# A change to a kernel

A Trainium2 kernel in Tile. Each change is traced through the code before it is run; then its result is given, and at the end why.

## The inputs

From the reference program:

~~~python
D_MODEL = 1024
BATCH = 1
SEQ = 256
DEPTH = 2
GRID_W = 64
HEAD_DIM = 64
A_HEADS = 8
A_KV_HEADS = 2
A_GROUPS = A_HEADS // A_KV_HEADS
Q_BLOCK = 128
ROPE_THETA = 10000.0
POOL_WINDOWS = (2, 4, 8, 16)
POOL_GROUP = 128
POOL_WIDTH = POOL_GROUP * len(POOL_WINDOWS)
C_HEADS = 8
NA_ROWS = 8
NA_COLS = 16
A_Q = A_HEADS * HEAD_DIM
A_KV = A_KV_HEADS * HEAD_DIM
C_W = C_HEADS * HEAD_DIM
N_BRANCH = 3
BRANCH_WIDTH = 512
IN_WIDTHS = (A_Q, A_KV, A_KV, POOL_WIDTH, C_W, C_W, C_W, N_BRANCH * D_MODEL)
D_IN = sum(IN_WIDTHS)
D_FF = 2816
CONV_W = 3
EPS = 1e-6
kernel_name = "hybrid_gated_axial_pool_natten_encoder"
_drawn_inputs = setup_inputs
def setup_inputs(seed: int = 0) -> dict:
    key = jax.random.key(seed)
    ks = jax.random.split(key, 20)
    n = lambda k, shape, s: jax.random.normal(k, shape, jnp.float32) * s
    L, D = DEPTH, D_MODEL
    return {
        "x": n(ks[0], (BATCH, SEQ, D), 1.0),
        "norm_mix_pre": 1.0 + n(ks[1], (L, D), 0.1),
        "norm_mix_post": 1.0 + n(ks[2], (L, D), 0.1),
        "norm_ffn_pre": 1.0 + n(ks[3], (L, D), 0.1),
        "norm_ffn_post": 1.0 + n(ks[4], (L, D), 0.1),
        "w_in": n(ks[5], (L, D, D_IN), D ** -0.5),
        "b_gate": n(ks[6], (L, N_BRANCH * D), 0.1),
        "qk_norm_q": 1.0 + n(ks[7], (L, HEAD_DIM), 0.1),
        "qk_norm_k": 1.0 + n(ks[8], (L, HEAD_DIM), 0.1),
        "w_pool": n(ks[9], (L, len(POOL_WINDOWS), POOL_GROUP, POOL_GROUP), POOL_GROUP ** -0.5),
        "pool_scale": 1.0 + n(ks[10], (L, POOL_WIDTH), 0.1),
        "rpb": n(ks[11], (L, C_HEADS, 2 * NA_ROWS - 1, 2 * NA_COLS - 1), 0.5),
        "w_branch": n(ks[12], (L, N_BRANCH, BRANCH_WIDTH, D), BRANCH_WIDTH ** -0.5),
        "w_out": n(ks[13], (L, D, D), D ** -0.5),
        "w_up": n(ks[14], (L, D, 2 * D_FF), D ** -0.5),
        "conv_w": n(ks[15], (L, CONV_W, 2 * D_FF), CONV_W ** -0.5),
        "conv_b": n(ks[16], (L, 2 * D_FF), 0.01),
        "w_down": n(ks[17], (L, D_FF, D), D_FF ** -0.5),
    }
def setup_inputs(seed=0):
    import zlib
    import numpy as np
    out = dict(_drawn_inputs(seed))
    spreads = {}
    factors = {'qk_norm_q': 4.442, 'qk_norm_k': 4.386, 'conv_b': 4.959}
    for name, (base, spread) in spreads.items():
        noise = np.random.default_rng([zlib.crc32(name.encode()), seed]).standard_normal(out[name].shape)
        drawn = base * np.exp(spread * noise) if base else spread * noise
        out[name] = __import__('jax').numpy.asarray(drawn.astype(out[name].dtype))
    for name, factor in factors.items():
        out[name] = (out[name] * factor).astype(out[name].dtype)
    return out
~~~

## The kernel

This version passes the check below.

~~~python
from contextlib import ExitStack
import numpy as np
import concourse.bass as bass
import concourse.tile as tile
from concourse import mybir
from concourse._compat import with_exitstack
from concourse.masks import make_identity
FT = mybir.dt.float32
FR = mybir.dt.float32r
AF = mybir.ActivationFunctionType
OP = mybir.AluOpType
AX = mybir.AxisListType
PSUM = bass.MemoryType.PSUM
D = 1024
S = 256
L = 2
HD = 64
NF = 22
EPS = 1e-6
CH = 1024
PN, LATER = 5, 100
NRAW, NSPL = 5, 6
NY = 20
TAIL_O, TAIL_D, LAG = 5, 6, 3
URGENT = 400
X1 = 4
P1, A0 = 3, 1
def chunk_list():
    out = []
    for l in range(L):
        def wide(name, i, c0, n):
            per = CH // n
            for k in range(0, 8, per):
                out.append((name, l, i, k, per, c0, n))
        wide("w_in", 0, 512, 256)
        wide("w_in", 0, 0, 512)
        for f in range(4):
            wide("w_in", 0, 768 + 128 * f, 128)
        for f in range(8):
            wide("w_in", 0, 1280 + 128 * f, 128)
        wide("w_in", 0, 2304, 512)
        for i in (1, 0, 2):
            for d in range(8):
                if d % 2 == 0:
                    out.append(("w_branch", l, i, 0, 4, 128 * d, 256))
                wide("w_in", 0, 2816 + 1024 * i + 128 * d, 128)
                if i == 2 and 1 <= d <= 8 - TAIL_O:
                    out.append(("w_out", l, 0, d - 1, 1, 0, 1024))
        for d in range(8 - TAIL_O, 8):
            out.append(("w_out", l, 0, d, 1, 0, 1024))
        wide("w_up", 0, 0, 256)
        wide("w_up", 0, 128 * NF, 256)
        for f in range(2, NF):
            wide("w_up", 0, 128 * f, 128)
            wide("w_up", 0, 128 * (NF + f), 128)
            if 0 <= f - LAG < NF - TAIL_D:
                out.append(("w_down", l, 0, f - LAG, 1, 0, 1024))
        for f in range(NF - TAIL_D, NF):
            out.append(("w_down", l, 0, f, 1, 0, 1024))
    return out
CHUNKS = chunk_list()
@with_exitstack
def encoder(ctx: ExitStack, tc: tile.TileContext, x, norms, wall, bgate, gqk, wpool, pscale,
            rpbt, convp, rope, inv, out):
    nc = tc.nc
    pe, act, dve, pool = nc.tensor, nc.scalar, nc.vector, nc.gpsimd
    const = ctx.enter_context(tc.tile_pool(name="const", bufs=1))
    sb = ctx.enter_context(tc.tile_pool(name="sb", bufs=1))
    ps = ctx.enter_context(tc.tile_pool(name="ps", bufs=1, space=PSUM))
    def psbank():
        return ps.tile([128, 512], FT, name="ps", bufs=8)
    def big():
        return sb.tile([128, 1088], FT, name="big", bufs=4)
    def ytile():
        return sb.tile([128, 256], FR, name="y", bufs=NY)
    def w2():
        return sb.tile([128, 512], FT, name="w2", bufs=6)
    def w1():
        return sb.tile([128, 256], FT, name="w1", bufs=6)
    def st(n=1):
        return sb.tile([128, 16], FT, name="st", bufs=16)[:, :n]
    xs = [const.tile([128, D], FT, name=f"x{t}") for t in range(2)]
    def brow(ap, n, parts=128):
        return bass.AP(tensor=ap.tensor, offset=ap.offset, ap=[[0, parts], [1, n]])
    def halves(a):
        return [a[:, :512], a[:, 512:]]
    gv = {}
    def load_g(kind, l):
        g = sb.tile([128, D], FT, name="gpre" if kind % 2 == 0 else "gpost", bufs=1)
        nc.sync.dma_start(g, brow(norms[kind, l], D))
        gv[kind, l] = g
    for h in range(2):
        nc.sync.dma_start(halves(xs[0])[h], halves(x[:128])[h])
    load_g(0, 0)
    ident = const.tile([128, 128], FT, name="ident")
    make_identity(nc, ident)
    mhalf = const.tile([128, 16], FT, name="mhalf")
    dve.memset(mhalf, -0.5)
    bg = const.tile([128, L, 24], FT, name="bg")
    ropec = const.tile([128, 2, 2, HD], FT, name="ropec")
    psc = const.tile([128, L, 4], FT, name="psc")
    cvp = const.tile([128, L, 2 * NF, 4], FT, name="cvp")
    invc = const.tile([128, 4, S], FT, name="invc")
    def load_consts():
        nc.sync.dma_start(bg, bgate)
        nc.sync.dma_start(psc, pscale)
        nc.sync.dma_start(cvp, convp)
        nc.sync.dma_start(invc.rearrange("p a b -> p (a b)"), brow(inv, 4 * S))
    raw, hi, lo = {}, {}, {}
    cur = {"dma": 0, "lo": 0, "used": 0}
    def feed_dma(upto=len(CHUNKS)):
        while cur["dma"] < upto and cur["dma"] < cur["lo"] + NRAW:
            c = cur["dma"]
            raw[c] = sb.tile([128, CH], FT, name="raw", bufs=NRAW)
            nc.sync.dma_start(raw[c], wall[c])
            cur["dma"] += 1
    def split(c, h):
        if h == 0:
            hi[c] = sb.tile([128, CH], FR, name="hi", bufs=NSPL)
            lo[c] = sb.tile([128, CH], FR, name="lo", bufs=NSPL)
        z = slice(h * CH // 2, (h + 1) * CH // 2)
        act.activation(hi[c][:, z], raw[c][:, z], AF.Copy)
        (pool if c % PN == 1 else dve).tensor_tensor(lo[c][:, z], raw[c][:, z], hi[c][:, z], op=OP.subtract)
        if h == 1:
            del raw[c]
            cur["lo"] += 1
            feed_dma()
    def feed(upto=len(CHUNKS)):
        at = tc.cur_priority
        tc.cur_priority = at + LATER
        while cur["lo"] < upto and cur["lo"] < min(cur["used"] + NSPL, cur["dma"]):
            c = cur["lo"]
            for h in range(2):
                split(c, h)
        tc.cur_priority = at
    nxt = {"c": 0}
    def take(name, n=1):
        got = []
        for _ in range(n):
            c = nxt["c"]
            assert CHUNKS[c][0] == name, (CHUNKS[c], name)
            w = CHUNKS[c][6]
            got.append((hi[c].rearrange("p (k n) -> p k n", n=w), lo[c].rearrange("p (k n) -> p k n", n=w)))
            nxt["c"] += 1
        return got
    def done(n=1):
        for c in range(cur["used"], cur["used"] + n):
            del lo[c], hi[c]
        cur["used"] += n
    def mm3(o, a, b, first, last):
        pe.matmul(o, a[0], b[0], start=first, stop=False)
        pe.matmul(o, a[0], b[1], start=False, stop=False)
        pe.matmul(o, a[1], b[0], start=False, stop=last)
    def split_from(o_hi, o_lo, src, scale=None):
        if scale is None:
            a = act.activation(o_hi, src, AF.Copy)
            b = dve.tensor_tensor(o_lo, src, o_hi, op=OP.subtract)
        else:
            a = act.activation(o_hi, src, AF.Copy, scale=scale)
            b = dve.scalar_tensor_tensor(o_lo, src, scale, o_hi.bitcast(FT), op0=OP.mult, op1=OP.subtract)
        return a, b
    hT, par = {}, {}
    def rstd(v, width=1):
        r = st(width)
        pool.tensor_tensor(r, v, mhalf[:, :width], op=OP.pow)
        return r
    def rms(aps):
        parts = st(2)
        for i, a in enumerate(aps):
            junk = w2()
            act.activation(junk, a, AF.Square, scale=D ** -0.5, accum_out=parts[:, i:i + 1])
        v = st()
        dve.tensor_scalar(v, parts[:, 0:1], parts[:, 1:2], EPS, op0=OP.add, op1=OP.add)
        return rstd(v)
    def new_h():
        hT["hi"] = sb.tile([128, 8, S], FR, name="hThi", bufs=1)
        hT["lo"] = sb.tile([128, 8, S], FR, name="hTlo", bufs=1)
    def urgent():
        return tc.high_priority(offset=URGENT)
    def norm_h(t, g):
        with urgent():
            r = rms(halves(xs[t]))
            xn = big()
            for h in range(2):
                c = slice(512 * h, 512 * h + 512)
                par["xn"] = dve.scalar_tensor_tensor(xn[:, c], xs[t][:, c], r, g[:, c], op0=OP.mult, op1=OP.mult)
        yield
        for h in range(2):
            p = psbank()
            for k in range(4):
                pe.transpose(p[:, 128 * k:128 * k + 128], xn[:, 512 * h + 128 * k:512 * h + 128 * k + 128], ident)
            o = [hT[z][:, 4 * h:4 * h + 4, t * 128:(t + 1) * 128] for z in ("hi", "lo")]
            with urgent():
                par["hi"], par["lo"] = split_from(o[0], o[1], p.rearrange("p (k n) -> p k n", k=4))
            yield
    def residual(t, banks, g):
        with urgent():
            r = rms(banks)
            mg = big()
            for h in range(2):
                dve.tensor_tensor(mg[:, 512 * h:512 * h + 512], banks[h], g[:, 512 * h:512 * h + 512], op=OP.mult)
            for h in range(2):
                c = slice(512 * h, 512 * h + 512)
                dve.scalar_tensor_tensor(xs[t][:, c], mg[:, c], r, xs[t][:, c], op0=OP.mult, op1=OP.add)
    def final(t, banks, g):
        residual(t, banks, g)
        yield
        for h in range(2):
            nc.sync.dma_start(halves(out[t * 128:t * 128 + 128])[h], halves(xs[t])[h])
    def boundary(t, banks, g, gn):
        residual(t, banks, g)
        yield from norm_h(t, gn)
    def kx(k, t):
        return [hT[z][:, k, t * 128:(t + 1) * 128] for z in ("hi", "lo")]
    def kall(k):
        return [hT[z][:, k, :] for z in ("hi", "lo")]
    def drive(g, n=1):
        for _ in range(n):
            next(g, None)
    def wstat(o, name, mid=None):
        (w,) = take(name)
        for k in range(8):
            if k == 4 and mid is not None:
                drive(mid)
            mm3(o, [w[0][:, k], w[1][:, k]], kall(k), k == 0, k == 7)
        done()
    def load_qk(l):
        gq = sb.tile([128, 4, HD], FT, name="gq", bufs=1)
        for j in range(2):
            nc.sync.dma_start(gq[:, j], brow(gqk[j, l], HD))
        rt = sb.tile([128, 2, 2, 2, HD], FT, name="rt", bufs=1)
        par["qk", l] = gq, rt
    def load_layer(l):
        wp = sb.tile([128, 4, 128], FT, name="wp", bufs=1)
        nc.sync.dma_start(wp, wpool[:, l])
        tab = sb.tile([128, 8, 2, 128], FT, name="rpbt", bufs=1)
        nc.sync.dma_start(tab, rpbt[l])
        par[l] = tab, wp
    def rope_tables(l):
        gq, rt = par["qk", l]
        for j in range(2):
            gsw = gq[:, 2 + j].rearrange("p (a b c) -> p a b c", a=2, b=2)
            gin = gq[:, j].rearrange("p (a b c) -> p a b c", a=2, b=2)
            for b in range(2):
                pool.tensor_copy(gsw[:, :, b], gin[:, :, 1 - b])
            for t in range(2):
                pool.tensor_tensor(rt[:, j, t, 0], ropec[:, t, 0], gq[:, j], op=OP.mult)
                pool.tensor_tensor(rt[:, j, t, 1], ropec[:, t, 1], gq[:, 2 + j], op=OP.mult)
    new_h()
    entry = [norm_h(t, gv[0, 0]) for t in range(2)]
    drive(entry[0])
    feed_dma(X1)
    for h in range(2):
        nc.sync.dma_start(halves(xs[1])[h], halves(x[128:])[h])
    feed_dma()
    with tc.issue_after(par["xn"].ins):
        split(0, 0)
    drive(entry[0])
    with tc.issue_after(par["hi"].ins), tc.issue_after(par["lo"].ins):
        split(0, 1)
    drive(entry[0])
    with tc.issue_after(par["hi"].ins), tc.issue_after(par["lo"].ins):
        feed(X1)
        drive(entry[1])
        feed(4)
    nc.sync.dma_start(ropec, rope)
    load_qk(0)
    feed()
    for l in range(L):
        gq, rt = par["qk", l]
        vA = sb.tile([128, 2, 128], FT, name="vA", bufs=1)
        q2 = [sb.tile([128, 4, S], FR, name="q2", bufs=2) for _ in range(2)]
        k2 = [sb.tile([128, S], FR, name="k2", bufs=2) for _ in range(2)]
        klo = sb.tile([128, S], FR, name="klo", bufs=1)
        halves64 = ((0, slice(0, 64), slice(64, 128)), (1, slice(64, 128), slice(0, 64)))
        def prep_a(t):
            with urgent():
                act.activation(vA[:, t], kvb[t][:, 128:256], AF.Copy)
                sq = big()
                act.activation(sq[:, 512:640], kvb[t][:, :128], AF.Square)
                act.activation(sq[:, :512], qb[t], AF.Square)
                ss = st(10)
                dve.tensor_reduce(ss, sq[:, :640].rearrange("p (h d) -> p h d", d=HD), axis=AX.X, op=OP.add)
                v = st(10)
                dve.tensor_scalar(v[:, :8], ss[:, :8], HD * EPS, None, op0=OP.add)
                dve.tensor_scalar(v[:, 8:], ss[:, 8:], 1.0 / HD, EPS, op0=OP.mult, op1=OP.add)
                r = rstd(v, 10)
                qn = big()
                for src, c0, n in ((qb[t], 0, 8), (kvb[t], 8, 2)):
                    dve.tensor_tensor(qn[:, c0 * HD:(c0 + n) * HD].rearrange("p (h d) -> p h d", d=HD),
                                      src[:, :n * HD].rearrange("p (h d) -> p h d", d=HD),
                                      r[:, c0:c0 + n, None].to_broadcast([128, n, HD]), op=OP.mult)
                r2 = big()
                r1 = sq
                for j, (c0, n) in enumerate(((0, 8), (8, 2))):
                    v = qn[:, c0 * HD:(c0 + n) * HD]
                    pool.tensor_tensor(r1[:, c0 * HD:(c0 + n) * HD].rearrange("p (h d) -> p h d", d=HD),
                                       v.rearrange("p (h d) -> p h d", d=HD),
                                       rt[:, j, t, 0][:, None, :].to_broadcast([128, n, HD]), op=OP.mult)
                    v5 = v.rearrange("p (h a b c) -> p h a b c", a=2, b=2, c=16)
                    o5 = r2[:, c0 * HD:(c0 + n) * HD].rearrange("p (h a b c) -> p h a b c", a=2, b=2, c=16)
                    t5 = rt[:, j, t, 1].rearrange("p (a b c) -> p a b c", a=2, b=2)
                    for b in range(2):
                        dve.tensor_tensor(o5[:, :, :, b], v5[:, :, :, 1 - b],
                                          t5[:, None, :, b].to_broadcast([128, n, 2, 16]), op=OP.mult)
                ro = qn
                dve.tensor_tensor(ro[:, :512].rearrange("p (i s d) -> p s i d", i=4, s=2),
                                  r1[:, :512].rearrange("p (s i d) -> p s i d", i=4, s=2),
                                  r2[:, :512].rearrange("p (s i d) -> p s i d", i=4, s=2), op=OP.add)
                dve.tensor_tensor(ro[:, 512:640], r1[:, 512:640], r2[:, 512:640], op=OP.add)
            yield
            p, p2 = psbank(), psbank()
            for i in range(4):
                pe.transpose(p[:, 128 * i:128 * i + 128], ro[:, 128 * i:128 * i + 128], ident)
            pe.transpose(p2[:, :128], ro[:, 512:640], ident)
            cs = slice(t * 128, (t + 1) * 128)
            with urgent():
                for s, r, z in halves64:
                    act.activation(k2[s][r, cs], p2[r, :128], AF.Copy)
                    act.activation(k2[s][z, cs], p2[r, :128], AF.Copy)
                    dve.tensor_tensor(klo[r, cs], p2[r, :128], k2[s][r, cs], op=OP.subtract)
                p = p.rearrange("p (i n) -> p i n", i=4)
                for s, r, z in halves64:
                    act.activation(q2[s][r, :, cs], p[r], AF.Copy)
                    dve.tensor_tensor(q2[s][z, :, cs], p[r], q2[s][r, :, cs], op=OP.subtract)
            yield
        ws = take("w_in", 6)
        kvb, qb = [None, None], [None, None]
        preps = [prep_a(0), prep_a(1)]
        for t in range(2):
            kvb[t], qb[t] = psbank(), psbank()
            for k in range(8):
                w = ws[k // 4]
                mm3(kvb[t][:, :256], kx(k, t), [w[0][:, k % 4], w[1][:, k % 4]], k == 0, k == 7)
                if t == 1 and k % 4 == 3:
                    done()
                    feed()
            for k in range(8):
                w = ws[2 + k // 2]
                mm3(qb[t], kx(k, t), [w[0][:, k % 2], w[1][:, k % 2]], k == 0, k == 7)
                if k % 2 == 1:
                    if t == 1:
                        done()
                        feed()
            if t == 0:
                drive(entry[1], 2)
                if l == 0:
                    rope_tables(0)
            drive(preps[t])
        if l == 0:
            load_consts()
        load_layer(l)
        tab, wp = par[l]
        load_g(1, l)
        load_g(2, l)
        yA, yB, yC = {}, {}, {}
        cq = sb.tile([128, 4, S], FT, name="cq", bufs=1)
        ck = sb.tile([128, 4, S], FT, name="ck", bufs=1)
        vb = sb.tile([128, 4, 512], FT, name="vb", bufs=1)
        WS = (0, 32, 96, 128)
        class AttA:
            P, PT, sp = {}, {}, {}
            def scores(self, h):
                s, i = h // 4, h % 4
                r = slice(64 * s, 64 * s + 64)
                p = psbank()
                p3 = p.rearrange("p (t n) -> p t n", t=2)
                for t in range(2):
                    cs = slice(t * 128, (t + 1) * 128)
                    pe.matmul(p3[:, t], q2[s][:, i, cs], k2[s], start=True, stop=False)
                    pe.matmul(p3[:, t], q2[s][r, i, cs], klo[r, :], start=False, stop=True)
                nm = st(2)
                dve.tensor_reduce(nm, p3, axis=AX.X, op=OP.max, negate=True)
                e = w2().rearrange("p (t n) -> p t n", t=2)
                sm = st(2)
                for t in range(2):
                    act.activation(e[:, t], p3[:, t], AF.Exp, bias=nm[:, t:t + 1], accum_out=sm[:, t:t + 1])
                self.P[h] = (e, sm)
            def scale(self, h):
                e, sm = self.P[h]
                rc = st(2)
                dve.reciprocal(rc, sm)
                for t in range(2):
                    dve.tensor_scalar(e[:, t], e[:, t], rc[:, t:t + 1], None, op0=OP.mult)
            def turn(self, h):
                e, _ = self.P.pop(h)
                p = psbank()
                p3 = p.rearrange("p (k n) -> p k n", k=2)
                for k in range(2):
                    for t in range(2):
                        pe.transpose(p3[:, k, t * 128:(t + 1) * 128], e[:, t, k * 128:(k + 1) * 128], ident)
                self.PT[h] = w2().rearrange("p (k n) -> p k n", k=2)
                act.activation(self.PT[h], p3, AF.Copy)
            def pv(self, j):
                p = psbank()
                for k in range(2):
                    for h in (2 * j, 2 * j + 1):
                        s = h // 4
                        o = 64 * (h % 2)
                        pe.matmul(p[o:o + 64, :S], vA[:, k, s * HD:(s + 1) * HD], self.PT[h][:, k], start=k == 0, stop=k == 1)
                yA[j] = (ytile(), ytile())
                split_from(yA[j][0], yA[j][1], p[:, :S])
        class AttC:
            P, PT = {}, {}
            def scores(self, h):
                i = h // 2
                r = slice(64 * (h % 2), 64 * (h % 2) + 64)
                p = psbank()
                p3 = p[:, :256].rearrange("p (t n) -> p t n", t=2)
                for b in range(4):
                    o = 64 * (b % 2)
                    pe.matmul(p3[o:o + 64, b // 2], cq[r, i, 64 * b:64 * b + 64], ck[r, i, WS[b]:WS[b] + 128],
                              start=True, stop=True)
                e = w1().rearrange("p (t n) -> p t n", t=2)
                mx, nm, sm = st(2), st(2), st(2)
                for t in range(2):
                    dve.tensor_tensor_reduce(e[:, t], p3[:, t], tab[:, h, t], op0=OP.add, op1=OP.max, scale=1.0,
                                             scalar=-3.0e38, accum_out=mx[:, t:t + 1])
                dve.tensor_scalar(nm, mx, -1.0, None, op0=OP.mult)
                for t in range(2):
                    act.activation(e[:, t], e[:, t], AF.Exp, bias=nm[:, t:t + 1], accum_out=sm[:, t:t + 1])
                self.P[h] = (e, sm)
            def scale(self, h):
                e, sm = self.P[h]
                rc = st(2)
                dve.reciprocal(rc, sm)
                for t in range(2):
                    dve.tensor_scalar(e[:, t], e[:, t], rc[:, t:t + 1], None, op0=OP.mult)
            def turn(self, h):
                e, _ = self.P.pop(h)
                p = psbank()
                p3 = p[:, :256].rearrange("p (k n) -> p k n", k=2)
                for t in range(2):
                    pe.transpose(p3[:, t], e[:, t], ident)
                self.PT[h] = w1().rearrange("p (k n) -> p k n", k=2)
                act.activation(self.PT[h], p3, AF.Copy)
            def pv(self, j):
                p = psbank()
                for b in range(4):
                    for h in (2 * j, 2 * j + 1):
                        o = 64 * (h % 2)
                        pe.matmul(p[o:o + 64, 64 * b:64 * b + 64], vb[:, b, h * HD:(h + 1) * HD],
                                  self.PT[h][:, b // 2, 64 * (b % 2):64 * (b % 2) + 64], start=True, stop=True)
                yC[j] = (ytile(), ytile())
                v = p[:, :S].rearrange("p (c r) -> p r c", r=4)
                split_from(yC[j][0].rearrange("p (r c) -> p r c", r=4), yC[j][1].rearrange("p (r c) -> p r c", r=4), v)
        def attend(a, feed_between=True):
            for n in range(12):
                if 2 <= n < 10:
                    a.turn(n - 2)
                if n < 8:
                    a.scores(n)
                if n >= 4 and n % 2 == 0 and (n - 4) // 2 < 4:
                    a.pv((n - 4) // 2)
                yield
                if n < 8:
                    a.scale(n)
        up = {}
        def pool_u(f, mid):
            if f == 0:
                up["u"] = big()[:, :1088].rearrange("p (g n) -> p g n", g=4)
                pool.memset(up["u"][:, :, :8], 0.0)
                pool.memset(up["u"][:, :, 264:272], 0.0)
            p = psbank()
            wstat(p[:, :S], "w_in", mid)
            act.activation(up["u"][:, f, 8:264], p[:, :S], AF.Copy)
        def pool_sums():
            u = up["u"]
            a, b = big().rearrange("p (g n) -> p g n", g=4), big().rearrange("p (g n) -> p g n", g=4)
            pool.tensor_tensor(a[:, :, :271], u[:, :, :271], u[:, :, 1:272], op=OP.add)
            pool.tensor_tensor(b[:, 1:, :269], a[:, 1:, :269], a[:, 1:, 2:271], op=OP.add)
            yield
            pool.tensor_tensor(a[:, 2:, :265], b[:, 2:, :265], b[:, 2:, 4:269], op=OP.add)
            pool.tensor_tensor(b[:, 3:, :257], a[:, 3:, :257], a[:, 3:, 8:265], op=OP.add)
            yield
            up["d"] = []
            for g in range(4):
                w = 2 ** (g + 1)
                src = (a, b)[g % 2]
                d = w1()
                pool.tensor_tensor(d, src[:, g, 8 - w // 2:264 - w // 2], invc[:, g], op=OP.mult)
                pool.tensor_tensor(d, d, u[:, g, 8:264], op=OP.subtract)
                up["d"].append(d)
                if g % 2:
                    yield
        def pool_out(gs):
            for g in gs:
                p = psbank()
                pe.matmul(p[:, :S], wp[:, g], up["d"][g], start=True, stop=True)
                yB[g] = (ytile(), ytile())
                split_from(yB[g][0], yB[g][1], p[:, :S], psc[:, l, g:g + 1])
        for f in range(4):
            pool_u(f, None)
            if f == 0:
                drive(preps[0])
            if f == P1:
                drive(preps[1])
            feed()
        pooling = pool_sums()
        att = attend(AttA())
        for f in range(8):
            p = psbank()
            wstat(p[:, :S], "w_in")
            o = (cq if f < 4 else ck)[:, f % 4].rearrange("p (c r) -> p r c", r=4)
            act.activation(o, p[:, :S].rearrange("p (r c) -> p r c", r=4), AF.Copy, scale=HD ** -0.5 if f < 4 else 1.0)
            if f == P1 - 4:
                drive(preps[1])
            if f >= A0:
                drive(att)
            feed()
            drive(pooling)
        ws = take("w_in", 4)
        vbk = [psbank(), psbank()]
        vn = [w2(), w2()]
        for k in range(8):
            for t in range(2):
                w = ws[k // 2]
                mm3(vbk[t], kx(k, t), [w[0][:, k % 2], w[1][:, k % 2]], k == 0, k == 7)
            if k % 2 == 1:
                done()
                drive(att)
                feed()
                if 1 < k < 7:
                    pool_out(range(k - 3, k - 1))
        for t in range(2):
            act.activation(vn[t], vbk[t], AF.Copy)
        for b in range(4):
            c0 = WS[b] // 4
            for r in range(4):
                pool.dma_start(vb[r:128:4, b, :], vn[r // 2][64 * (r % 2) + c0:64 * (r % 2) + c0 + 32, :])
        for _ in att:
            pass
        if l == 0:
            dve.tensor_scalar(bg, bg, 0.5, None, op0=OP.mult)
        acc = [sb.tile([128, 4, S], FT, name="q2", bufs=2) for _ in range(2)]
        att = attend(AttC())
        merged = {}
        ob = []
        def gated(i, d, y, wz):
            p = psbank()
            for c in range(4):
                mm3(p[:, :S], [wz[z][:, c, 128 * (d % 2):128 * (d % 2) + 128] for z in range(2)], y[c], c == 0, c == 3)
            if d % 2 == 1:
                done()
            wstat(p[:, S:], "w_in")
            g = w1()
            act.activation(g, p[:, S:], AF.Tanh, bias=bg[:, l, 8 * i + d:8 * i + d + 1], scale=0.5)
            a = acc[d // 4][:, d % 4]
            if i == 1:
                dve.scalar_tensor_tensor(a, g, 1.0, p[:, :S], op0=OP.add, op1=OP.mult)
                return
            m = w1()
            dve.scalar_tensor_tensor(m, g, 1.0, p[:, :S], op0=OP.add, op1=OP.mult)
            if i == 0:
                dve.tensor_tensor(a, a, m, op=OP.add)
                return
            dve.tensor_tensor(m, a, m, op=OP.add)
            if d == 0:
                merged["hi"] = sb.tile([128, 8, S], FR, name="vb", bufs=1)
            if d % 4 == 0:
                merged["lo"] = sb.tile([128, 4, S], FR, name=("cq", "ck")[d // 4], bufs=1)
            merged[d] = merged["hi"][:, d], merged["lo"][:, d % 4]
            act.activation(merged[d][0], m, AF.Copy, scale=0.5)
            dve.scalar_tensor_tensor(merged[d][1], m, 0.5, merged[d][0].bitcast(FT), op0=OP.mult, op1=OP.subtract)
        def rows(bank, lhs, t, w, h, first, last):
            mm3(bank, [z[:, t * 128:(t + 1) * 128] for z in lhs], [z[:, 0, 512 * h:512 * h + 512] for z in w], first, last)
        for i, y in ((1, yB), (0, yA), (2, yC)):
            if i == 2:
                for _ in att:
                    pass
                ob = [[psbank(), psbank()] for _ in range(2)]
            for d in range(8):
                if d % 2 == 0:
                    (wz,) = take("w_branch")
                gated(i, d, y, wz)
                if i < 2:
                    drive(att)
                if i == 2 and 1 <= d <= 8 - TAIL_O:
                    (w,) = take("w_out")
                    for t in range(2):
                        for h in range(2):
                            rows(ob[t][h], merged[d - 1], t, w, h, d == 1, False)
                    done()
                feed()
        def tail(name, lhs, ns, bound):
            ws, m = [], len(ns)
            order = [(j, h) for j in range(m - 2) for h in range(2)] + [(j, h) for h in range(2) for j in (m - 2, m - 1)]
            for t in range(2):
                for j, h in order:
                    if j == len(ws):
                        ws += take(name)
                    rows(ob[t][h], lhs[ns[j]], t, ws[j], h, ns[j] == 0, j + 1 == m)
                    if t == 1 and h == 1:
                        done()
                        if j + 1 == m:
                            drive(bound[1])
                        if j >= m - 2:
                            drive(bound[0])
                        feed()
                if t == 0:
                    drive(bound[0])
        new_h()
        bound = [boundary(t, ob[t], gv[1, l], gv[2, l]) for t in range(2)]
        tail("w_out", merged, range(8 - TAIL_O, 8), bound)
        ws = take("w_up", 4)
        tb = [psbank(), psbank()]
        tk = [w2(), w2()]
        for t in range(2):
            for z in range(2):
                for k in range(8):
                    w = ws[2 * z + k // 4]
                    mm3(tb[t][:, S * z:S * z + S], kx(k, t), [w[0][:, k % 4], w[1][:, k % 4]], k == 0, k == 7)
                    if k % 4 == 3 and t == 0:
                        drive(bound[1], z * (k // 7) * 2)
                    elif k % 4 == 3:
                        done()
                        if k < 7 or z == 0:
                            feed()
            act.activation(tk[t], tb[t], AF.Copy)
            if t == 0:
                for _ in bound[1]:
                    pass
        feed()
        load_g(3, l)
        ob = [[psbank(), psbank()] for _ in range(2)]
        gT = {}
        def down(f, t, h, w):
            rows(ob[t][h], gT[f], t, w, h, f == 0, f == NF - 1)
        def conv(f, p):
            u = w2()
            for z in range(2):
                j = f + NF * z
                c = S * z
                act.activation(u[:, c:c + S], p[:, c:c + S], AF.Identity, bias=cvp[:, l, j, 3:4], scale=cvp[:, l, j, 1:2])
                dve.scalar_tensor_tensor(u[:, c + 1:c + S], p[:, c:c + S - 1], cvp[:, l, j, 0:1], u[:, c + 1:c + S], op0=OP.mult, op1=OP.add)
                dve.scalar_tensor_tensor(u[:, c:c + S - 1], p[:, c + 1:c + S], cvp[:, l, j, 2:3], u[:, c:c + S - 1], op0=OP.mult, op1=OP.add)
            ge = w1()
            act.activation(ge, u[:, S:], AF.Gelu_apprx_tanh)
            g = w1()
            dve.tensor_tensor(g, ge, u[:, :S], op=OP.mult)
            gT[f] = (ytile(), ytile())
            split_from(gT[f][0], gT[f][1], g)
        for f in range(2, NF):
            p = psbank()
            wstat(p[:, :S], "w_up")
            feed()
            if f < 4:
                q = psbank()
                for z in range(2):
                    for t in range(2):
                        c = S * z + 128 * (f - 2)
                        pe.transpose(q[:, S * z + 128 * t:S * z + 128 * t + 128], tk[t][:, c:c + 128], ident)
                conv(f - 2, q)
            wstat(p[:, S:], "w_up")
            if f == NF - 1:
                feed()
                feed()
            conv(f, p)
            if 0 <= f - LAG < NF - TAIL_D:
                (w,) = take("w_down")
                for t in range(2):
                    for h in range(2):
                        down(f - LAG, t, h, w)
                done()
            feed()
            if f == 4 and l + 1 < L:
                load_g(0, l + 1)
                load_qk(l + 1)
            if f == 8 and l + 1 < L:
                rope_tables(l + 1)
        if l + 1 < L:
            new_h()
            bound = [boundary(t, ob[t], gv[3, l], gv[0, l + 1]) for t in range(2)]
        else:
            bound = [final(t, ob[t], gv[3, l]) for t in range(2)]
        tail("w_down", gT, range(NF - TAIL_D, NF), bound)
        entry = bound
    for _ in entry[1]:
        pass
    assert nxt["c"] == len(CHUNKS)
def _constants():
    t = np.arange(S)
    f = np.float32(10000.0) ** (-np.arange(0, 32, 2, dtype=np.float32) / np.float32(32))
    r = np.zeros((S, 2, HD), np.float32)
    for a, pos in enumerate((t // 64, t % 64)):
        ang = pos.astype(np.float32)[:, None] * f[None, :]
        c, s = np.cos(ang), np.sin(ang)
        r[:, 0, 32 * a:32 * a + 32] = np.concatenate([c, c], 1)
        r[:, 1, 32 * a:32 * a + 32] = np.concatenate([-s, s], 1)
    rope = np.ascontiguousarray(r.reshape(2, 128, 2, HD).transpose(1, 0, 2, 3))
    inv = np.zeros((4, S), np.float32)
    for g in range(4):
        w = 2 ** (g + 1)
        n = np.minimum(t + w - w // 2, S) - np.maximum(t - w // 2, 0)
        inv[g] = np.float32(1) / n.astype(np.float32)
    return rope, inv
def _window():
    b = np.arange(4)
    col = np.arange(16)
    row = np.arange(4)
    start = np.array([0, 8, 24, 32])
    kc = np.arange(32)
    c = (16 * b[:, None] + col)[:, :, None, None, None]
    k = (start[:, None] + kc)[:, None, None, :, None]
    r = row[None, None, :, None, None]
    kr = row[None, None, None, None, :]
    c, k, r, kr = np.broadcast_arrays(c, k, r, kr)
    cs = np.clip(c - 8, 0, 48)
    ok = (k >= cs) & (k < cs + 16)
    dr = kr - r + 7
    dc = np.where(ok, k - c + 15, 0)
    return [z.reshape(2, 128, 128) for z in (dr, dc, ok)]
def _layout(inp):
    a = {}
    wall = np.empty((len(CHUNKS), 128, CH), np.float32)
    for n, (name, l, i, k0, per, c0, w) in enumerate(CHUNKS):
        m = inp[name][l]
        if name == "w_branch":
            m = m[i]
        wall[n] = m[128 * k0:128 * (k0 + per), c0:c0 + w].reshape(per, 128, w).transpose(1, 0, 2).reshape(128, CH)
    a["x"] = np.ascontiguousarray(inp["x"].reshape(S, D))
    a["norms"] = np.stack([inp[n] for n in ("norm_mix_pre", "norm_mix_post", "norm_ffn_pre", "norm_ffn_post")])
    a["wall"] = wall
    a["bgate"] = np.ascontiguousarray(inp["b_gate"].reshape(L, 24, 128).transpose(2, 0, 1))
    a["gqk"] = np.stack([inp["qk_norm_q"], inp["qk_norm_k"]])
    a["wpool"] = np.ascontiguousarray(inp["w_pool"].transpose(2, 0, 1, 3))
    a["pscale"] = np.ascontiguousarray(inp["pool_scale"].reshape(L, 4, 128).transpose(2, 0, 1))
    dr, dc, ok = _window()
    t = np.where(ok, inp["rpb"][:, :, dr, dc], np.float32(-1e30))
    a["rpbt"] = np.ascontiguousarray(t.transpose(0, 3, 1, 2, 4))
    cv = np.concatenate([inp["conv_w"], inp["conv_b"][:, None]], 1)
    a["convp"] = np.ascontiguousarray(cv.reshape(L, 4, 2 * NF, 128).transpose(3, 0, 2, 1))
    a["rope"], a["inv"] = _constants()
    return a
def kernel(**inputs):
    import concourse.bacc as bacc
    from concourse.bass_utils import run_bass_kernel_spmd
    arrays = _layout({k: np.asarray(v) for k, v in inputs.items()})
    nc = bacc.Bacc("TRN2", target_bir_lowering=False, num_devices=1)
    args = [nc.dram_tensor(f"in_{k}", v.shape, mybir.dt.from_np(v.dtype), kind="ExternalInput").ap()
            for k, v in arrays.items()]
    args.append(nc.dram_tensor("out_x", (S, D), FT, kind="ExternalOutput").ap())
    with tile.TileContext(nc) as tc:
        encoder(tc, *args)
    r = run_bass_kernel_spmd(nc, [{f"in_{k}": v for k, v in arrays.items()}], core_ids=[0])
    return r.results[0]["out_x"].reshape(1, S, D)
~~~

## The check

Each version is built for the chip and then run in the instruction-level simulator with its race detector on. The run must end, and the outputs must be finite and agree with the reference within bounds. A version can fail by a data race, a semaphore race, a deadlock, NaN or inf, wrong values, a read of memory that it has not written, or a refusal by the build. The simulator fills memory that was never written with NaN and refuses most reads of bytes that still belong to an earlier tile. Tile gives a tile its slot at its first write; tiles of one tag take their slots in the order in which the code first writes them, while other ready work may be reordered; a deadlock over slots is found when the kernel is built. The race detector takes semaphore waits and drains, with what follows from them, as order. Queue order serves between TensorE's matmuls and transposes, except in the row-tile case below; on another engine it does not order a compute instruction's write after an earlier compute instruction's read, whatever the distance. It also counts as data races, when nothing orders them, two engines on one PSUM bank and 32-partition quadrant, reads included; two matmuls from different row tiles of one tiling mode into one bank and quadrant; and two Pool instructions in which different Q7 cores both read or both write the same 16 partitions, the cores being counted from each operand's start partition. A wait on an engine's compute instruction covers its earlier compute instructions. Most reads of SBUF or PSUM bytes last written under another tensor's name are refused, padding included.

## Change 1, to the kernel above

~~~diff
--- before.py
+++ after.py
@@ -91,7 +91,13 @@
         gv[kind, l] = g
     for h in range(2):
         nc.sync.dma_start(halves(xs[0])[h], halves(x[:128])[h])
-    load_g(0, 0)
+    grow = const.tile([1, D], FT, name="grow")
+    act.dma_start(grow, brow(norms[0, 0], D, 1))
+    ones = const.tile([1, 128], FT, name="ones")
+    dve.memset(ones, 1.0)
+    gfirst = [psbank(), psbank()]
+    for h in range(2):
+        pe.matmul(gfirst[h], ones, halves(grow)[h], start=True, stop=True)
     ident = const.tile([128, 128], FT, name="ident")
     make_identity(nc, ident)
     mhalf = const.tile([128, 16], FT, name="mhalf")
@@ -183,7 +189,7 @@
             xn = big()
             for h in range(2):
                 c = slice(512 * h, 512 * h + 512)
-                par["xn"] = dve.scalar_tensor_tensor(xn[:, c], xs[t][:, c], r, g[:, c], op0=OP.mult, op1=OP.mult)
+                par["xn"] = dve.scalar_tensor_tensor(xn[:, c], xs[t][:, c], r, g[h], op0=OP.mult, op1=OP.mult)
         yield
         for h in range(2):
             p = psbank()
@@ -209,7 +215,7 @@
             nc.sync.dma_start(halves(out[t * 128:t * 128 + 128])[h], halves(xs[t])[h])
     def boundary(t, banks, g, gn):
         residual(t, banks, g)
-        yield from norm_h(t, gn)
+        yield from norm_h(t, halves(gn))
     def kx(k, t):
         return [hT[z][:, k, t * 128:(t + 1) * 128] for z in ("hi", "lo")]
     def kall(k):
@@ -247,7 +253,7 @@
                 pool.tensor_tensor(rt[:, j, t, 0], ropec[:, t, 0], gq[:, j], op=OP.mult)
                 pool.tensor_tensor(rt[:, j, t, 1], ropec[:, t, 1], gq[:, 2 + j], op=OP.mult)
     new_h()
-    entry = [norm_h(t, gv[0, 0]) for t in range(2)]
+    entry = [norm_h(t, gfirst) for t in range(2)]
     drive(entry[0])
     feed_dma(X1)
     for h in range(2):
~~~

### Trace

**Step 1. The hunks.**
- Hunk 1 drops `load_g(0, 0)`. It adds `grow` ([1, 1024] FT, const pool) filled by `act.dma_start`, `ones` ([1, 128] FT, const pool) filled by `dve.memset`, and two `psbank()` tiles `gfirst`, each written by one matmul.
- Hunk 2 makes `norm_h` read `g[h]` in place of `g[:, c]`.
- Hunk 3 passes `halves(gn)` from `boundary`.
- Hunk 4 passes `gfirst` to the two entry generators.

**Step 2. The row load.** `act.dma_start(grow, brow(norms[0, 0], D, 1))` builds a source of `[[0, 1], [1, 1024]]`, shape [1, 1024], equal to the shape of `grow`. The source and destination are both fp32, so there is no cast. A plain copy issued from ACT takes the hardware descriptor path, which the Trainium skill's DMA page permits. All 1024 elements that `halves(grow)` later reads are written under the name `grow`. Tile places the wait between the DMA and the matmul, as it does for every tile.

**Step 3. The broadcast matmul.** `pe.matmul(gfirst[h], ones, halves(grow)[h], start=True, stop=True)` has stationary [1, 128], moving [1, 512] and output [128, 512]. The contraction length is 1 and both operands start at partition 0. The output is 512 fp32, exactly one 2 KiB bank. Element (p, n) is 1.0 · norms[0, 0, 512h + n], which is the row that the old broadcast DMA placed in each partition. h = 0 covers columns 0..511 and h = 1 covers 512..1023, so values agree. `start=True` makes the write overwrite, and nothing else accumulates in either bank. Both operands are FT, as in `AttC.scores`. Numerically this line holds.

**Step 4. The new DVE operand.** In `scalar_tensor_tensor(xn[:, c], xs[t][:, c], r, g[h], ...)` the tensor inputs are `xs[t]` in SBUF and `g[h]` in PSUM. The skill's PSUM page allows VectorE at most one PSUM tensor input, and there is one. `r` is a [128, 1] scalar in SBUF. The shapes are [128, 512] throughout. For `boundary`, `halves(gn)` gives two [128, 512] SBUF slices of `gv[2, l]` or `gv[0, l+1]`, the same columns as before. Legal on both paths.

**Step 5. Is `gv[0, 0]` still wanted anywhere?** Its only read was `norm_h(t, gv[0, 0])`, now replaced. Later reads are `gv[1, l]`, `gv[2, l]`, `gv[3, l]` and `gv[0, l + 1]` with l = 0, which `load_g(0, l + 1)` fills at f == 4. No key is missing. The "gpre" tag is still used by kinds 0 and 2, so its 4096 bytes per partition remain allocated; they are not given back to pay for `grow`.

**Step 6. PSUM slots and order.** Could `gfirst` starve the eight banks? The two tiles take the first two slots. `entry[0]` takes two more for its transposes. The last read of `gfirst` comes in the first `drive(entry[1])`, placed before the layer loop. Layer 0 then takes `kvb[0]`, `qb[0]`, two transposes of `entry[1]`, and later tiles. Up to the first drive of `entry[1]` only four tiles have been drawn, so no earlier tile depends on a slot that `gfirst` must release. For their data the DVE reads depend on x, `r`, `grow` and `ones`, and nothing they stand behind needs a PSUM tile beyond these four. There is no cycle.

**Step 7. Bank conflicts.** Within each `gfirst` bank, PE writes once and then DVE reads twice, for t = 0 and t = 1. ACT never touches these banks. The write precedes the reads by a true dependency, and the next user of the slot waits for the release that follows the reads. No unordered pair is found.

**Step 8. Space in SBUF.** Does the const pool still fit beside `sb`? The new tiles look tiny because they have one partition, but a tile with fewer partitions still reserves its bytes on all 128. So `grow` costs 4096 bytes and `ones` 512 bytes per partition, 4608 together. The rest per partition is as follows.

Const before the change:
- x0 and x1 8192, ident 512, mhalf 64, bg 192.
- ropec 1024, psc 32, cvp 2·44·4·4 = 1408, invc 4096.
- Sum: 15520.

Pool `sb`:
- big 4·4352 = 17408; y 20·1024 = 20480; w2 6·2048 = 12288; w1 6·1024 = 6144; st 16·64 = 1024. Running total 57344.
- gpre and gpost 8192 → 65536.
- raw 5·4096 = 20480 → 86016.
- hi and lo 2·6·4096 = 49152 → 135168.
- hThi and hTlo 16384 → 151552.
- gq 1024, rt 2048, wp 2048 → 156672.
- rpbt 8·2·128·4 = 8192 → 164864.
- vA 1024, q2 8192, k2 2048, klo 1024 → 177152.
- cq and ck 8192 → 185344; vb 8192 → 193536.

The `merged` and `acc` tiles reuse the names vb, cq, ck and q2 at equal or smaller size and add nothing.

The total before is 193536 + 15520 = 209056 bytes. The skill's SBUF page gives 224 KiB active less 16 KiB of descriptor scratch, about 208 KiB, that is 212992 bytes. The passing version leaves 3936 bytes. After the change the total is 213664, which is 672 bytes over.

**Step 9. Can anything shrink that sum?** All sizes are multiples of 32 bytes, so padding adds nothing and removes nothing. Both pools are entered on `ctx` and live for the whole kernel, so they cannot overlay each other. The removed `load_g(0, 0)` was one tile of a tag that persists, as step 5 showed. `grow` alone, at 4096 bytes, already exceeds the 3936 left. The only softness is the "about" in the 208 KiB figure; 224 − 16 is exact in KiB.

**Step 10. Weighing.** The data path is sound: right values, legal PSUM operand, ordered banks, no slot cycle. The fault is allocation, 672 bytes past the usable partition. It is independent of schedule and met at build, before any simulation. The forecast is a refusal by the build for lack of SBUF space.

Verdict before the run: the build refuses it (chance of passing: 6 in 100).

### Result

The version was refused by the build.

~~~text
ValueError: Not enough space for pool "sb" with 189 kb per partition, max_allocated=0 in MemoryType.SB. There was 188.1875 kb per partition left
  Pool allocated at kernel.py:68
  line 750, in kernel: encoder(tc, *args)
~~~

## Trying a fix

Step 8 found it: "sb" needs 193536 bytes, the message's 189 kb, against 188.1875 kb, or 192704, left. The shortfall is 832 bytes, 160 above step 8's 672. The repair must free that; `grow` fits the idle "gpre" slot until `load_g(2, 0)`.

~~~diff
--- before.py
+++ after.py
@@ -92,5 +92,5 @@
     for h in range(2):
         nc.sync.dma_start(halves(xs[0])[h], halves(x[:128])[h])
-    grow = const.tile([1, D], FT, name="grow")
+    grow = sb.tile([128, D], FT, name="gpre", bufs=1)[:1, :]
     act.dma_start(grow, brow(norms[0, 0], D, 1))
     ones = const.tile([1, 128], FT, name="ones")
~~~

Const loses 4096 bytes and `sb` gains none, so 196800 bytes should be left for 193536, a margin of 3264. `load_g(2, 0)` now waits for the two broadcast matmuls, which need no later tile, so no slot cycle arises. Only row 0 of the slot is written and read. The remaining risk is a fault in the one-row matmul or its PSUM reads that the refusal hid; the trace makes that unlikely. Chance of passing: 88 in 100.

The patched version passed the check.

The run confirms that the allocation now fits and that the one-row matmul and its PSUM reads pass the check. It does not test the 3264-byte margin itself, and the patched version was not run on a chip. For the check, the patch cures the fault: it frees the missing bytes and keeps the broadcast by matmul. It gives up only a slot of its own for `grow`. The equally large "gpost" slot, idle until `load_g(1, 0)`, is another place, not tried here.

## Why change 1 failed

The rule that decides is that a tile of one partition still reserves its bytes on every partition, as step 8 applies it; the Trainium skill's SBUF page bounds the total. Before the change the row went straight into the "gpre" slot, which "sb" counts anyway, so nothing extra stood in "const" and 3776 bytes were to spare.

On a chip. The build refuses this version, so no program exists and nothing reaches a chip.

The trace in hindsight. Step 8 decided it, with step 9. The "sb" sum of step 8 is confirmed by the message.

Step 8 is false in "leaves 3936 bytes" and "672 bytes over": the message gives 3776 and 832. Step 9 repeats "the 3936 left"; the right value is 3776. Step 10 repeats the 672 as "672 bytes past the usable partition"; the shortfall is 832. The printed const tiles do sum to 15520 before and 20128 after. With 192704 left, that makes 212832, which is 160 below the assumed 212992. The printed code does not show where those 160 bytes go.

The room was smaller than step 8 took it to be, so the "about" that step 9 left open did not save the version; the message does not tell whether the bound is lower or something else holds those bytes. The data-path conclusions of steps 2, 3, 4 and 7 agree with the patched version, which keeps that path and passes.

To carry over. When a change adds tiles to a nearly full SBUF, add up every tag's bytes per partition times its `bufs`, counting a one-partition tile at its full row size. Check also whether the removed load's tag is still in use before crediting its space.
